# A change to a kernel

A Trainium2 kernel in raw Bass. Each change is traced through the code before it is run; then its result is given, and at the end why.

## The inputs

From the reference program:

~~~python
D_MODEL = 1024
BATCH = 1
SEQ = 512
DEPTH = 1
CHUNK = 64
Q_BLOCK = 128
ROPE_THETA = 10000.0
NORM_EPS = 1e-6
DA_HEADS = 4
DA_QK_DIM = 64
DA_V_DIM = 2 * DA_QK_DIM
DA_WIDTH = DA_HEADS * DA_V_DIM
HG_HEADS = 4
HG_DIM = 128
HG_WIDTH = HG_HEADS * HG_DIM
RW_HEADS = 8
RW_DIM = 64
RW_WIDTH = RW_HEADS * RW_DIM
RW_DECAY_LORA = 64
RW_A_LORA = 64
RW_V_LORA = 32
RW_GATE_LORA = 128
RW_GN_EPS = 64e-5
RW_COLS = (RW_WIDTH, RW_WIDTH, RW_WIDTH, RW_DECAY_LORA, RW_A_LORA, RW_GATE_LORA)
RW_SHIFT_WIDTH = sum(RW_COLS)
RW_SPLIT_IDX = tuple(np.cumsum(RW_COLS)[:-1].tolist())
N_BRANCHES = 3
FFN_HIDDEN = -(-8 * D_MODEL // (3 * 256)) * 256
ADA_WIDTH = 6 * D_MODEL
COL_SIZES = (
    2 * DA_HEADS * DA_QK_DIM, 2 * DA_HEADS * DA_QK_DIM, DA_WIDTH,
    HG_WIDTH, HG_WIDTH, HG_WIDTH, HG_WIDTH,
    RW_SHIFT_WIDTH,
    N_BRANCHES * D_MODEL,
)
IN_COLS = sum(COL_SIZES)
SPLIT_IDX = tuple(np.cumsum(COL_SIZES)[:-1].tolist())
~~~

The reference program's inputs, by name, type and shape:

~~~text
x: float32 [1, 512, 1024]
c: float32 [1, 1024]
positions: int32 [1, 512]
ada_w: float32 [1, 1024, 6144]
ada_b: float32 [1, 6144]
norm_mix_w: float32 [1, 1024]
norm_ffn_w: float32 [1, 1024]
w_in: float32 [1, 1024, 8448]
da_lambda: float32 [1, 4, 64]
da_subln_w: float32 [1, 128]
hg_lb: float32 [1, 512]
hg_norm_w: float32 [1, 128]
rw_mu: float32 [1, 1792]
rw_w0: float32 [1, 512]
rw_w2: float32 [1, 64, 512]
rw_a0: float32 [1, 512]
rw_a2: float32 [1, 64, 512]
rw_g2: float32 [1, 128, 512]
rw_k_k: float32 [1, 512]
rw_k_a: float32 [1, 512]
rw_r_k: float32 [1, 8, 64]
rw_gn_w: float32 [1, 512]
rw_gn_b: float32 [1, 512]
rw_v0: float32 [0, 512]
rw_v1: float32 [0, 512, 32]
rw_v2: float32 [0, 32, 512]
w_branch_a: float32 [1, 512, 1024]
w_branch_b: float32 [1, 512, 1024]
w_branch_c: float32 [1, 512, 1024]
w_out: float32 [1, 1024, 1024]
ffn_w_in: float32 [1, 1024, 5632]
ffn_w_out: float32 [1, 2816, 1024]
final_norm_w: float32 [1024]
~~~

## The kernel

This version passes the check below. Parts that the changes do not touch are left out, as marked.

~~~python
from contextlib import ExitStack
import concourse.bass as bass
from concourse import mybir
F32 = mybir.dt.float32
F32R = mybir.dt.float32r
U8 = mybir.dt.uint8
I32 = mybir.dt.int32
ALU = mybir.AluOpType
ACT = mybir.ActivationFunctionType
AX_X = mybir.AxisListType.X
P = 128
D = 1024
T = 512
KC = D // P
TB = T // P
# ... lines 16 to 23 left out
LEVELS = 7
RW_LEVELS = 6
# ... lines 26 to 33 left out
EARLY = [
    [("rw lora", 2), ("rw kk", 2), ("rw kn", 4)] + [(("rw sums", n), 4) for n in range(3)]
    + [("rw pro", 2)] + [(("rw lev", i), 1) for i in range(1, RW_LEVELS - 1)]
# ... lines 37 to 39 left out
    [(("hg z", 0), 2), (("hg z", 1), 2)] + [(("hg sc", lev), 1) for lev in range(1, LEVELS + 1)]
    + [("hg past", 2), ("hg left", 1)] + [(("hg tok", c), 1) for c in range(TB)] + [("hg ss", 2), ("hg end", 0)],
# ... lines 42 to 73 left out
def panel_stream(w_in, ada_w, wbr, w_out, f_in, f_out):
    def stationary(w, col, kc=KC):
        return w.rearrange("(k p) n -> p k n", p=P)[:, 0:kc, col:col + 256]
    def moving(w, half, col):
        return w.rearrange("(k p) n -> p k n", p=P)[:, 4 * half:4 * half + 4, col:col + 512]
# ... lines 79 to 124 left out
def bank_plan():
# ... lines 126 to 157 left out
    def inverse_start(n):
# ... lines 159 to 161 left out
        for ab in range(2):
            for g in range(2):
                b.add("rw sc", n, ab, g)
# ... lines 165 to 214 left out
    for lev in range(LEVELS):
        for half in range(2):
            b.add("hg sc", lev, half)
# ... lines 218 to 258 left out
        for which in range(2):
# ... lines 260 to 282 left out
def build(nc, x, ada_w, w_in, wba, wbb, wbc, w_out, f_in, f_out, w2, a2, g2,
# ... lines 284 to 286 left out
    with ExitStack() as ctx:
# ... lines 288 to 311 left out
        def at(name, kb, shape, dt=F32):
            n = 2 if dt == U8 else 4
            for extent in shape[1:]:
                n *= extent
            assert kb * 1024 + n <= size, (name, kb + n / 1024, size / 1024)
            return nc.alloc_sbuf_tensor_at(name, shape, dt, offset=base + int(kb * 1024))
# ... lines 318 to 328 left out
        gate_lo = at("gate_lo", 56, [P, T])
        bonus = at("bonus", 58, [8, T])
        lora_w = at("lora_w", 60, [P, 2, T])
        lora_in = at("lora_in", 64, [P, T])
        u_prev = at("u_prev", 66, [P, 2, T + 1])
        decay = at("decay", 72, [P, 4, T])
        shifted = at("shifted", 80, [P, 32, 65])
        cum = at("cum", 88.125, [P, 4, T])
        squares = at("squares", 0, [P, 4, T])
        kfac = at("kfac", 8, [P, 4, T])
        restart = at("restart", 8, [P, T])
        AR = at("AR", 0, [P, 4, 8, 2, 64])
        BK = at("BK", 72, [P, 4, 8, 2, 64])
        X = at("X", 16, [P, 8, 64])
        LX = at("LX", 18, [P, 8, 64])
        XT = [at("XT0", 20, [P, 8, 64]), at("XT1", 22, [P, 8, 64])]
        UV = [[at(f"UV{p}{ab}", 24 + 4 * p + 2 * ab, [P, T]) for ab in range(2)] for p in range(2)]
        SC = [[at(f"SC{p}{ab}", 40 + 8 * p + 4 * ab, [P, 8, P]) for ab in range(2)] for p in range(2)]
        KBtok = [at(f"KBtok{ab}", 88.25 + 2 * ab, [P, T]) for ab in range(2)]
        rhs_u = at("rhs_u", 92.25, [P, 2, 256])
        M = at("M", 94.25, [P, 4, 64])
        epi = at("epi", 48, [P, 4, T])
        epi2 = at("epi2", 72, [P, 4, T])
        ob_hi = at("ob_hi", 16, [P, 4, T], F32R)
        ob_lo = at("ob_lo", 24, [P, 4, T], F32R)
        Z = at("Z", 40, [P, 4, T])
        Hb = at("Hb", 24, [P, 4, T])
        Hq = at("Hq", 32, [P, 4, T])
        Hg = at("Hg", 16, [P, 4, T])
        Hk = at("Hk", 48, [P, 4, T])
        Hv = at("Hv", 56, [P, TB, T])
# ... lines 360 to 366 stand in the diff
        oa_hi = at("oa_hi", 32, [P, 4, T], F32R)
        oa_lo = at("oa_lo", 40, [P, 4, T], F32R)
        qk = at("qk", 48, [P, 2, 4, T])
        v_tok = at("v_tok", 64, [P, TB, T])
        cos_sin = at("cos_sin", 92, [P, 2, T])
        rot = at("rot", 76, [P, 4, T])
        prob = at("prob", 72, [P, 3, 2, T])
        probT = [at("probT0", 84, [P, T]), at("probT1", 90, [P, T])]
        turns = at("turns", 70, [P, T])
        pos_i = at("pos_i", 70, [P, T], I32)
        ang = at("ang", 64, [P, 3, T])
        att = at("att", 86, [P, T])
        att2 = at("att2", 88, [P, T])
        lam_in = at("lam_in", 95.25, [P, 256])
        sg = [at("sg0", 0, [P, 3, 2, T])[:, :, :, :], at("sg1", 48, [P, 3, 2, T])[:, :, :, :]]
        sg += [nc.alloc_sbuf_tensor_at(f"sg{2 + n}", [P, 3, 2, T], F32, offset=place)[:, :, :, :] for n, place in enumerate(h_place)]
        br = [at("br0", 12, [P, 2, T])[:, :, :], at("br1", 72, [P, 2, T])[:, :, :]]
        br += [nc.alloc_sbuf_tensor_at(f"br{2 + n}", [P, 2, T], F32, offset=place + 12 * 1024)[:, :, :]
               for n, place in enumerate(h_place)]
        mg_hi = at("mg_hi", 60, [P, KC, T], F32R)
        mg_lo = at("mg_lo", 76, [P, KC, T], F32R)
        mg = at("mg", 92, [P, 2, T])
        spare_hi = at("spare_hi", 36, [P, 2048], F32R)
        spare_lo = at("spare_lo", 44, [P, 2048], F32R)
        x1 = at("x1", 0, [P, TB, D])
        x1_norm = at("x1_norm", 16, [P, TB, D])
        h_tmp2 = at("h_tmp2", 32, [P, 2, T])
        hid = at("hid", 16, [P, FFN // P, T])
        d_hi = at("d_hi", 60, [P, 4, T], F32R)
        d_lo = at("d_lo", 68, [P, 4, T], F32R)
        f_tmp = at("f_tmp", 76, [P, 2, T])
# ... lines 398 to 401 left out
        bank_free = [ctx.enter_context(nc.semaphore(f"bank{b}_free")) for b in range(BANKS)]
        raw_loaded = [ctx.enter_context(nc.semaphore(f"raw{s}_loaded")) for s in range(RAW)]
        def sem(name):
            return ctx.enter_context(nc.semaphore(name))
        s_act_step = sem("act_step")
        s_ada_step = sem("ada_step")
        s_angles = sem("angles")
        s_c_act = sem("c_act")
        s_constants_in = sem("constants_in")
        s_cos_sin = sem("cos_sin")
        s_d_hi = sem("d_hi")
        s_d_lo = sem("d_lo")
        s_da_hi = sem("da_hi")
        s_da_lo = sem("da_lo")
        s_da_out = sem("da_out")
        s_da_p = sem("da_p")
        s_da_rstd = sem("da_rstd")
        s_da_sq = sem("da_sq")
        s_down_k = sem("down_k")
        s_dve_step = sem("dve_step")
        s_ffn_sig = sem("ffn_sig")
        s_rms = sem("rms")
        s_rstd = sem("rstd")
        s_final_weight_in = sem("final_weight_in")
        s_gate_bias_in = sem("gate_bias_in")
        s_gmul = sem("gmul")
        s_h_hi = sem("h_hi")
        s_h_lo = sem("h_lo")
        s_hg_e_b = sem("hg_e_b")
        s_hg_e_last = sem("hg_e_last")
# ... lines 432 to 438 stand in the diff
        s_hg_q_b = sem("hg_q_b")
        s_hg_state = sem("hg_state")
        s_hg_lev = sem("hg_lev")
        s_hg_ln = sem("hg_ln")
        s_hg_ls_less_z = sem("hg_ls_less_z")
        s_hg_out = sem("hg_out")
        s_hg_rel = sem("hg_rel")
        s_hg_rstd = sem("hg_rstd")
        s_hg_split = sem("hg_split")
        s_hg_sq = sem("hg_sq")
        s_lam_dot = sem("lam_dot")
        s_lam_exp = sem("lam_exp")
        s_lambda_in = sem("lambda_in")
        s_lora_in = sem("lora_in")
        s_masks = sem("masks")
        s_masks_in = sem("masks_in")
        s_max = sem("max")
        s_merged = sem("merged")
        s_mg_hi = sem("mg_hi")
        s_mg_sum = sem("mg_sum")
        s_normed = sem("normed")
        s_panel_hi = sem("panel_hi")
        s_panel_taken = sem("panel_taken")
        s_panel_used = sem("panel_used")
        s_positions_in = sem("positions_in")
        s_roped = sem("roped")
        s_rw_e_bk = sem("rw_e_bk")
        s_rw_e_r = sem("rw_e_r")
        s_rw_factor = sem("rw_factor")
        s_rw_recip = sem("rw_recip")
# ... lines 469 to 498 left out
        def up(semaphore):
            counts[semaphore.name] = counts.get(semaphore.name, 0) + 1
            return counts[semaphore.name]
        def bank_of(*use):
            return psum[plan.of[use][0]]
        def full(*use):
            bank, k = plan.of[use]
            return bank_full[bank], k + 1
# ... lines 507 to 548 left out
        SS, RSTD, OM_MU, OM_KA, BLAST, HLAST, MX, RS, LR, NLAM, SUBW, NB, SUM, FAC = (
            0, 4, 8, 22, 42, 74, 90, 96, 98, 100, 101, 104, 110, 116)
        def col(k, n=1):
            return small[:, k:k + n]
        def blk16(k):
            return small[:, k:k + 16]
        HALF = (slice(0, 64), slice(64, 128))
# ... lines 556 to 560 left out
        def halves(tile, s):
            return tile[:, :, :].rearrange("p a (n s) -> p (a n) s", s=2 * s)
# ... lines 563 to 576 left out
        def _(pool):
            for tb in range(TB):
                pool.dma_start(x_in[:, tb, :], x[tb * P:tb * P + P, :]).then_inc(s_x_in[tb], 16)
            pool.wait_ge(s_panel_taken, 7)
            pool.dma_start(lev_f32[:, :, :], levels.rearrange("p (l c) -> p l c", c=64)).then_inc(s_masks_in, 16)
            def gate_bias(g):
                pool.dma_start(gate_row[:, g, :], gate_b[3 * D * g + 2 * D:3 * D * g + 3 * D].rearrange(
                    "(a n) -> a n", a=1).to_broadcast([P, D])).then_inc(s_gate_bias_in, 16)
            gate_bias(0)
            pool.dma_start(lora_w[0:64, 0, :], w2).then_inc(s_lora_in, 16)
            pool.dma_start(lora_w[64:128, 0, :], a2).then_inc(s_lora_in, 16)
            pool.dma_start(lora_w[:, 1, :], g2).then_inc(s_lora_in, 16)
            pool.wait_ge(s_masks_in, 16)
            nc.gpsimd.tensor_copy(lev64[:, :, :], lev_f32[:, :, :]).then_inc(s_masks, 1)
            pool.wait_ge(s_masks, up(s_masks))
            pool.wait_ge(s_rw_state, 1)
            pool.dma_start(pos_i[:, :], positions.rearrange("(a n) -> a n", a=1).to_broadcast([P, T])
                           ).then_inc(s_positions_in, 16)
            pool.dma_start(lam_in[:, :], lam.rearrange("(a n) -> a n", a=1).to_broadcast([P, 256])
                           ).then_inc(s_lambda_in, 16)
            def reload(dst, u, n, arrived):
                pool.wait_ge(*spilled(u + n - 2))
                pool.wait_ge(*spilled(u + n - 1))
                pool.dma_start(dst, early_out[u:u + n].rearrange("u p t -> p u t")).then_inc(arrived, 16)
            for c in range(PAIRS):
                if c >= 2:
                    pool.wait_ge(*full("rw o", c - 2))
                for ab in range(2):
                    nc.gpsimd.memset(UV[c % 2][ab][HALF[1 - ab], :], 0.0).then_inc(s_rw_zero, 1)
                    pool.wait_ge(s_rw_zero, up(s_rw_zero))
            pool.wait_ge(*full("rw o", PAIRS - 1))
            reload(Z[:, :, :], E_Z, 4, s_z_in)
# ... lines 609 to 615 stand in the diff
                if ready:
                    pool.wait_ge(*full(*ready))
                reload(br[j], E_RW + 2 * j, 2, s_branch_in[j])
                reload(sg[j].rearrange("p g m t -> p (g m) t"), e_gates(j), 6, s_gates_in[j])
            gate_bias(1)
            pool.wait_ge(s_mg_sum, 2)
            pool.dma_start(x1[:, :, :], x.rearrange("(b p) d -> p b d", p=P)).then_inc(s_x_again, 16)
            pool.wait_ge(s_x1_ready, 2 * TB)
            pool.dma_start(final_row[:, :], final_w.rearrange("(a n) -> a n", a=1).to_broadcast([P, D])
                           ).then_inc(s_final_weight_in, 16)
            for tb in range(TB):
                pool.wait_ge(s_y_ready, tb + 1)
                pool.dma_start(out[tb * P:tb * P + P, :], y[:, tb, :]).then_inc(s_stored, 16)
            pool.wait_ge(s_stored, 16 * TB)
        @block.scalar
        def _(act):
            do = nc.scalar.activation
            split_next = [0]
            def split_hi():
                m = split_next[0]
                split_next[0] += 1
                if m >= len(weights):
                    return
                src = loaded(act, weights[m])
                if freed_by[m] is not None:
                    slot_released(act, freed_by[m])
                elif m == len(weights) - 1:
                    act.wait_ge(*full("ffn", FFN // 256 - 1, 1, 1))
                do(hi_slots[slots[m]][:, 0:src.shape[1]], src, ACT.Copy).then_inc(s_panel_hi, 1)
                act.wait_ge(s_panel_hi, up(s_panel_hi))
            evicted = [0]
# ... lines 647 to 660 left out
            def norm(k, tb, src, dst):
# ... lines 662 to 665 left out
                do(dst[:, tb, :], src[:, tb, :], ACT.Square, accum_out=col(SS + tb)).then_inc(s_act_step, 1)
                act.wait_ge(s_act_step, up(s_act_step))
                do(col(RSTD + tb), col(SS + tb), ACT.Sqrt, scale=1.0 / D, bias=cst[:, C_EPS:C_EPS + 1])\
# ... lines 669 to 671 left out
                do(dst[:, tb, :], src[:, tb, :], ACT.Copy, scale=col(RSTD + tb)).then_inc(s_normed, 1)
                act.wait_ge(s_normed, up(s_normed))
            def first_h(kc):
# ... lines 675 to 678 left out
                do(h_tmp[:, kc % 2, :], bank_of("h", 0, kc)[:, :], ACT.Identity, scale=gmul[:, 0, kc:kc + 1],
                   bias=ada_cols[:, kc:kc + 1]).then_inc(free_sem("h", 0, kc), 1)
# ... lines 681 to 683 left out
            def second_h(n):
                q, kc = divmod(n, KC)
                if second_by_act(n):
# ... lines 687 to 690 left out
                    do(second_ring(n), bank_of("h", 1, q, kc)[:, 0:256], ACT.Identity, scale=gmul[:, 1, kc:kc + 1],
                       bias=ada_cols[:, 24 + kc:24 + kc + 1]).then_inc(free_sem("h", 1, q, kc), 1)
# ... lines 693 to 704 left out
            for n in range(7):
                split_hi()
                for b in (2 * n, 2 * n + 1):
# ... lines 708 to 713 left out
                    do(u_prev[:, b % 2, 1:T + 1], ps[:, :], ACT.Copy, scale=vc[:, V_MU + b:V_MU + b + 1])\
# ... lines 715 to 722 left out
            for c in range(4):
                act.wait_ge(*full("rw w", c))
                ps = bank_of("rw w", c)
                do(decay[:, c, :], ps[:, :], ACT.Sigmoid, bias=vc[:, V_W0 + c:V_W0 + c + 1]).then_inc(free_sem("rw w", c), 1)
                act.wait_ge(*freed("rw w", c))
            act.wait_ge(s_rw_k_k, 4)
            for c in range(4):
                act.wait_ge(*full("rw a", c))
                ps = bank_of("rw a", c)
                do(B[:, c, :], ps[:, :], ACT.Sigmoid, bias=vc[:, V_A0 + c:V_A0 + c + 1]).then_inc(free_sem("rw a", c), 1)
# ... lines 733 to 741 left out
            do(shifted[:, :, 1:65], chunks(cum), ACT.Exp, scale=-DECAY).then_inc(s_rw_e_r, 1)
            act.wait_ge(s_rw_e_r, up(s_rw_e_r))
            do(col(FAC, 32), chunks(cum)[:, :, 63], ACT.Exp, scale=-DECAY).then_inc(s_rw_factor, 1)
            act.wait_ge(s_rw_factor, up(s_rw_factor))
            do(cum[:, :, :], cum[:, :, :], ACT.Exp, scale=DECAY).then_inc(s_rw_e_bk, 1)
# ... lines 747 to 756 left out
            def take_first(n):
                for g in range(2):
                    act.wait_ge(*full("rw n", n, g))
                    ps = bank_of("rw n", n, g)
                    do(LX[:, 4 * g:4 * g + 4, :], by_chunk(ps[:, 0:256]), ACT.Copy, scale=-1.0)\
# ... lines 762 to 771 left out
            def take_r(c, ab):
                new = HALF[1 - ab]
                for g in range(2):
                    act.wait_ge(*full("rw r", c, ab, g))
                    ps = bank_of("rw r", c, ab, g)
                    do(rhs_u[new, g, :], ps[new, 0:256], ACT.Copy, scale=-1.0).then_inc(free_sem("rw r", c, ab, g), 1)
# ... lines 778 to 791 left out
            for i in range(1, RW_LEVELS):
                take_t(0, i)
                if i < RW_LEVELS - 1:
                    early(("rw lev", i))
            for c in range(PAIRS - 1):
                if c == 2:
                    act.wait_ge(s_lam_dot, 2)
                    do(col(LR, 2), col(LR, 2), ACT.Exp).then_inc(s_lam_exp, 1)
# ... lines 800 to 827 left out
            early(("rw fin", 4))
            take_o(c)
            act.wait_ge(s_angles, 2)
            do(cos_sin[:, :, :], ang[:, 0:2, :], ACT.Sin).then_inc(s_cos_sin, 1)
            act.wait_ge(s_cos_sin, up(s_cos_sin))
            early("rw mean")
            early("rw var")
            act.wait_ge(*freed("rw mean", 3))
            do(chunks(epi), O, ACT.Square).then_inc(s_rw_sq, 1)
            act.wait_ge(s_rw_sq, up(s_rw_sq))
            for c in range(4):
                act.wait_ge(*full("rw var", c))
                ps = bank_of("rw var", c)
                do(epi[:, c, :], ps[:, :], ACT.Ln, scale=1.0 / 64, bias=cst[:, C_GEPS:C_GEPS + 1])\
                    .then_inc(free_sem("rw var", c), 1)
                act.wait_ge(*freed("rw var", c))
            do(epi[:, :, :], epi[:, :, :], ACT.Exp, scale=-0.5).then_inc(s_rw_rstd, 1)
            act.wait_ge(s_rw_rstd, up(s_rw_rstd))
            early("rw g")
            early("rw past")
            act.wait_ge(*freed("rw g", 3))
            do(oc_hi[:, :, :], epi2[:, :, :], ACT.Copy).then_inc(s_rw_hi, 1)
            act.wait_ge(s_rw_hi, up(s_rw_hi))
            early("rw end")
            act.wait_ge(s_rw_split, 1)
            split_hi()
            act.wait_ge(s_z_in, 16)
            do(q_lev[:, :, :], Z[:, :, :], ACT.Abs).then_inc(s_act_step, 1)
            act.wait_ge(s_act_step, up(s_act_step))
            do(q_lev[:, :, :], q_lev[:, :, :], ACT.Exp, scale=-1.0).then_inc(s_act_step, 1)
            act.wait_ge(s_act_step, up(s_act_step))
# ... lines 859 to 865 stand in the diff
                act.wait_ge(*full("hg v", tb))
                ps = bank_of("hg v", tb)
                do(Hv[:, tb, :], ps[:, :], ACT.Copy).then_inc(free_sem("hg v", tb), 1)
                act.wait_ge(*freed("hg v", tb))
            early(("hg z", 0))
            early(("hg z", 1))
            act.wait_ge(s_hg_in, 16)
            do(Hg[:, :, :], Hg[:, :, :], ACT.Silu).then_inc(s_hg_silu, 1)
            act.wait_ge(s_hg_silu, up(s_hg_silu))
            act.wait_ge(s_hg_last, 1)
# ... lines 876 to 898 stand in the diff
                act.wait_ge(s_hg_near, up(s_hg_near))
            do(ST[HALF[1], :, :, 0:64].rearrange("p c h t -> p (c h) t"),
               bcast(cst[HALF[1], C_ONES:C_ONES + 64].unsqueeze(1), 64, 16, 64), ACT.Copy, scale=0.0).then_inc(s_hg_near, 1)
            act.wait_ge(s_hg_near, up(s_hg_near))
            for half in range(2):
                act.wait_ge(*full("hg x", half))
                ps = bank_of("hg x", half)
                do(ST[HALF[0], 2 * half:2 * half + 2, :, 64:128], ps[HALF[0], :].rearrange("p (c h t) -> p c h t", c=2, h=4),
                   ACT.Copy).then_inc(free_sem("hg x", half), 1)
                act.wait_ge(*freed("hg x", half))
            early("hg past")
            early("hg left")
            for c in range(TB - 1):
                act.wait_ge(*full("hg tok", c))
                do(k_tok[:, c, :], bank_of("hg tok", c)[:, :], ACT.Copy).then_inc(free_sem("hg tok", c), 1)
                act.wait_ge(*freed("hg tok", c))
            early(("hg tok", 0))
            early(("hg tok", 1))
            for c in range(TB):
                if c == 2:
                    early(("hg tok", 2))
                act.wait_ge(*full("hg o", c))
                ps = bank_of("hg o", c)
                do(q_lev[:, :, c * P:c * P + P], ps[:, :].rearrange("p (h t) -> p h t", h=4), ACT.Copy)\
                    .then_inc(free_sem("hg o", c), 1)
                act.wait_ge(*freed("hg o", c))
            early(("hg tok", 3))
            do(k_lev[:, :, :], q_lev[:, :, :], ACT.Square).then_inc(s_hg_sq, 1)
            act.wait_ge(s_hg_sq, up(s_hg_sq))
            early("hg ss")
            for h in range(4):
                act.wait_ge(*full("hg ss", h))
                ps = bank_of("hg ss", h)
                do(Z[:, h, :], ps[:, :], ACT.Ln, scale=1.0 / P, bias=cst[:, C_EPS:C_EPS + 1])\
# ... lines 933 to 935 left out
            do(Z[:, :, :], Z[:, :, :], ACT.Exp, scale=-0.5).then_inc(s_hg_rstd, 1)
# ... lines 937 to 948 left out
            for t_ in range(4 * TB + 5):
                n = (t_ % TB + 1) * P
                h = t_ // 4 - 1
                if t_ < 4 * TB:
                    for m in range(2):
# ... lines 954 to 957 left out
                        do(prob[:, t_ % 3, m, 0:n], ps[:, 0:n], ACT.Exp, scale=0.125, bias=col(NB + 2 * (t_ % 3) + m),
                           accum_out=col(SUM + 2 * (t_ % 3) + m)).then_inc(free_sem("da s", t_, m), 1)
# ... lines 960 to 977 left out
                elif h >= 0 and t_ % 4 == 2:
                    act.wait_ge(*full("da ss", h))
                    ps = bank_of("da ss", h)
                    do(att2[:, :], ps[:, :], ACT.Ln, scale=1.0 / P, bias=cst[:, C_EPS:C_EPS + 1])\
                        .then_inc(free_sem("da ss", h), 1)
                    act.wait_ge(*freed("da ss", h))
                    do(att2[:, :], att2[:, :], ACT.Exp, scale=-0.5).then_inc(s_da_rstd, 1)
# ... lines 985 to 1039 left out
            for tb in range(TB):
                act.wait_ge(s_x2_ready, 2 * tb + 2)
                do(y[:, tb, :], x1[:, tb, :], ACT.Square, accum_out=col(SS + tb)).then_inc(s_act_step, 1)
                act.wait_ge(s_act_step, up(s_act_step))
                do(col(RSTD + tb), col(SS + tb), ACT.Sqrt, scale=1.0 / D, bias=cst[:, C_EPS:C_EPS + 1])\
# ... lines 1045 to 1048 left out
        def _(dve):
            v = nc.vector
            stream_next, split_next, taken = [0], [0], [0]
            def tt(out_, a, b, op):
                return v.tensor_tensor(out_, a, b, op)
# ... lines 1054 to 1089 left out
            def take_panel():
# ... lines 1091 to 1098 left out
                tt(lo_slots[slots[m]][:, 0:n], src, hi_slots[slots[m]][:, 0:n].bitcast(F32), ALU.subtract)\
# ... lines 1100 to 1110 left out
            def row_rstd(k, tb):
                dve.wait_ge(s_rms, TB * k + tb + 1)
                v.reciprocal(col(RSTD + tb), col(RSTD + tb)).then_inc(s_rstd, 1)
# ... lines 1114 to 1119 left out
            def first_low(kc):
                dve.wait_ge(s_h_hi, kc + 1)
                tt(hlo[:, kc, :], h_tmp[:, kc % 2, :], hhi[:, kc, :].bitcast(F32), ALU.subtract).then_inc(s_h_lo, 1)
                dve.wait_ge(s_h_lo, up(s_h_lo))
            def second_scaled(n):
                q, kc = divmod(n, KC)
# ... lines 1126 to 1132 left out
            def second_low(n):
                dve.wait_ge(s_h_hi, 8 + n + 1)
                tt(second_half(hlo, n), second_ring(n), second_half(hhi, n).bitcast(F32), ALU.subtract).then_inc(s_h_lo, 1)
# ... lines 1136 to 1140 left out
            ts(col(OM_MU, 14), vc[:, V_MU:V_MU + 14], -1.0, ALU.mult, 1.0, ALU.add).then_inc(s_dve_step, 1)
            dve.wait_ge(s_dve_step, up(s_dve_step))
            ts(col(OM_KA, 4), vc[:, V_KA:V_KA + 4], -1.0, ALU.mult, 1.0, ALU.add).then_inc(s_dve_step, 1)
            dve.wait_ge(s_dve_step, up(s_dve_step))
            ts(col(SUBW), vc[:, V_SUB:V_SUB + 1], 1.0 - LAM_INIT, ALU.mult).then_inc(s_dve_step, 1)
# ... lines 1146 to 1169 left out
            for n in range(7):
                take_panel()
                for b in (2 * n, 2 * n + 1):
# ... lines 1173 to 1176 left out
                    stt(dst, ps[:, :], col(OM_MU + b), u_prev[:, b % 2, 0:T], ALU.mult, ALU.add)\
# ... lines 1178 to 1201 left out
            for c in range(4):
                dve.wait_ge(*freed("rw a", c))
                ts(kfac[:, c, :], B[:, c, :], vc[:, V_KA + c:V_KA + c + 1], ALU.mult, col(OM_KA + c), ALU.add)\
# ... lines 1205 to 1250 left out
            def angles(x_):
# ... lines 1252 to 1263 left out
                ts(turns[:, :], turns[:, :], ROUND, ALU.subtract).then_inc(s_dve_step, 1)
# ... lines 1265 to 1276 left out
            fac = col(FAC, 32).rearrange("p (a c) -> p a c", c=8)
            def begin_inverse(n):
# ... lines 1279 to 1282 left out
                for ab in range(2):
                    for g in range(2):
                        dve.wait_ge(*full("rw sc", n, ab, g))
                        ps = bank_of("rw sc", n, ab, g)
                        mask = cst[:, C_MASK + P * ab:C_MASK + P * ab + P]
                        tt(SC[n % 2][ab][:, 4 * g:4 * g + 4, :], four(ps[:, :]), bcast(mask.unsqueeze(1), P, 4, P), ALU.mult)\
                            .then_inc(free_sem("rw sc", n, ab, g), 1)
                        dve.wait_ge(*freed("rw sc", n, ab, g))
# ... lines 1291 to 1318 left out
            for i in range(1, RW_LEVELS):
                level(0, i)
                if i < RW_LEVELS - 1:
                    early(("rw lev", i))
            for c in range(PAIRS - 1):
# ... lines 1324 to 1326 left out
                elif c == 1:
                    angles(0)
                    dve.wait_ge(s_lambda_in, 16)
                    for x_ in range(2):
# ... lines 1331 to 1333 left out
                        v.reduce_sum(col(LR + x_), pair[:, 0, :], AX_X).then_inc(s_lam_dot, 1)
# ... lines 1335 to 1346 left out
            stt(col(NLAM), col(LR + 1), -LAM_INIT, col(LR), ALU.add, ALU.subtract).then_inc(s_dve_step, 1)
# ... lines 1348 to 1360 left out
                dve.wait_ge(*full("rw mean", c))
                ps = bank_of("rw mean", c)
                stt(o_rows(c), by_chunk(ps[:, :]), -1.0 / 64, o_rows(c), ALU.mult, ALU.add).then_inc(free_sem("rw mean", c), 1)
                dve.wait_ge(*freed("rw mean", c))
            for c in range(4):
                dve.wait_ge(*full("rw bv", c))
                ps = bank_of("rw bv", c)
                tt(epi2[:, c, :], V[:, c, :], ps[:, :], ALU.mult).then_inc(free_sem("rw bv", c), 1)
                dve.wait_ge(*freed("rw bv", c))
            early("rw var")
            dve.wait_ge(s_rw_rstd, 1)
            tt(O, O, chunks(epi), ALU.mult).then_inc(s_dve_step, 1)
            dve.wait_ge(s_dve_step, up(s_dve_step))
            for c in range(4):
                ts(o_rows(c), o_rows(c), vc[:, V_GNW + c:V_GNW + c + 1], ALU.mult, vc[:, V_GNB + c:V_GNB + c + 1], ALU.add)\
                    .then_inc(s_dve_step, 1)
                dve.wait_ge(s_dve_step, up(s_dve_step))
            early("rw g")
            early("rw past")
            tt(O, O, chunks(epi2), ALU.add).then_inc(s_dve_step, 1)
            dve.wait_ge(s_dve_step, up(s_dve_step))
            for c in range(4):
                dve.wait_ge(*full("rw g", c))
                ps = bank_of("rw g", c)
                tt(by_chunk(epi2[:, c, :]), o_rows(c), by_chunk(ps[:, :]), ALU.mult).then_inc(free_sem("rw g", c), 1)
                dve.wait_ge(*freed("rw g", c))
            dve.wait_ge(s_rw_hi, 1)
            tt(oc_lo[:, :, :], epi2[:, :, :], oc_hi[:, :, :].bitcast(F32), ALU.subtract).then_inc(s_rw_split, 1)
            dve.wait_ge(s_rw_split, up(s_rw_split))
            early("rw end")
            take_panel()
# ... lines 1392 to 1398 stand in the diff
            v.memset(again, 1.0).then_inc(s_dve_step, 1)
            dve.wait_ge(s_dve_step, up(s_dve_step))
            v.memset(again.rearrange("p (c t) -> p c t", c=TB)[:, :, 0:1], 0.0).then_inc(s_dve_step, 1)
            dve.wait_ge(s_dve_step, up(s_dve_step))
# ... lines 1403 to 1408 stand in the diff
            v.tensor_copy(blk16(BLAST), blk16(HLAST)).then_inc(s_hg_last, 1)
            dve.wait_ge(s_hg_last, up(s_hg_last))
            v.memset(near[:, :, :, :], 0.0).then_inc(s_dve_step, 1)
            dve.wait_ge(s_dve_step, up(s_dve_step))
            def rel(i):
# ... lines 1414 to 1422 stand in the diff
                for half in range(2):
                    dve.wait_ge(*full("hg sc", lev, half))
                    v.copy_predicated(near[:, 2 * half:2 * half + 2, :, :].rearrange("p c h t -> p (c h) t"), mask,
                                      by_chunk(bank_of("hg sc", lev, half)[:, :])).then_inc(free_sem("hg sc", lev, half), 1)
                    dve.wait_ge(*freed("hg sc", lev, half))
            for i in range(LEVELS):
                s = 1 << i
# ... lines 1430 to 1449 stand in the diff
            early("hg past")
            early("hg left")
            early(("hg tok", 0))
            dve.wait_ge(s_hg_e_last, 1)
            for c in range(TB - 1):
                dve.wait_ge(*full("hg s", c))
                ps = bank_of("hg s", c)
                if c == 0:
                    v.tensor_copy(Hs[:, 1, :, :], four(ps[:, :])).then_inc(free_sem("hg s", c), 1)
                    dve.wait_ge(*freed("hg s", c))
                else:
                    for h in range(4):
                        stt(Hs[:, c + 1, h, :], Hs[:, c, h, :], col(HLAST + TB * h + c), ps[:, h * P:h * P + P], ALU.mult, ALU.add)\
                            .then_inc(free_sem("hg s", c) if h == 3 else s_dve_step, 1)
                        if h < 3:
                            dve.wait_ge(s_dve_step, up(s_dve_step))
                    dve.wait_ge(*freed("hg s", c))
            early(("hg tok", 1))
            early(("hg tok", 2))
            early(("hg tok", TB - 1))
            early("hg ss")
            early("hg end")
            take_panel()
            dve.wait_ge(s_hg_rstd, 1)
            dve.wait_ge(s_hg_silu, 1)
            for h in range(4):
                tt(q_lev[:, h, :], q_lev[:, h, :], Z[:, h, :], ALU.mult).then_inc(s_dve_step, 1)
                dve.wait_ge(s_dve_step, up(s_dve_step))
                stt(q_lev[:, h, :], q_lev[:, h, :], vc[:, V_HGN:V_HGN + 1], Hg[:, h, :], ALU.mult, ALU.mult)\
                    .then_inc(s_hg_out, 1)
                dve.wait_ge(s_hg_out, up(s_hg_out))
            for h in range(4):
                dve.wait_ge(s_hg_hi, h + 1)
                tt(ob_lo[:, h, :], q_lev[:, h, :], ob_hi[:, h, :].bitcast(F32), ALU.subtract)\
# ... lines 1484 to 1496 left out
            for t_ in range(4 * TB + 5):
                if t_ < 4 * TB:
                    n, nb = (t_ % TB + 1) * P, NB + 2 * (t_ % 3)
                    for m in range(2):
                        dve.wait_ge(*full("da s", t_, m))
                        v.reduce_max(col(MX + m), bank_of("da s", t_, m)[:, 0:n], AX_X).then_inc(s_dve_step, 1)
                        dve.wait_ge(s_dve_step, up(s_dve_step))
                        ts(col(nb + m), col(MX + m), -0.125, ALU.mult).then_inc(s_max, 1)
                        dve.wait_ge(s_max, up(s_max))
                if 1 <= t_ <= 4 * TB:
# ... lines 1507 to 1509 left out
                    v.reciprocal(col(RS, 2), col(SUM + 2 * r, 2)).then_inc(s_dve_step, 1)
                    dve.wait_ge(s_dve_step, up(s_dve_step))
                    tt(col(LR), col(RS + 1), col(NLAM), ALU.mult).then_inc(s_dve_step, 1)
                    dve.wait_ge(s_dve_step, up(s_dve_step))
                    p0, p1 = prob[:, r, 0, 0:n], prob[:, r, 1, 0:n]
                    ts(p0, p0, col(RS), ALU.mult).then_inc(s_dve_step, 1)
                    dve.wait_ge(s_dve_step, up(s_dve_step))
                    stt(p0, p1, col(LR), p0, ALU.mult, ALU.add).then_inc(s_da_p, 1)
# ... lines 1518 to 1521 left out
                if h >= 0 and t_ % 4 == 3:
                    dve.wait_ge(s_da_rstd, h + 1)
                    stt(att[:, :], att[:, :], col(SUBW), att2[:, :], ALU.mult, ALU.mult).then_inc(s_da_out, 1)
                    dve.wait_ge(s_da_out, up(s_da_out))
                h = t_ // 4 - 2
                if h >= 0 and t_ % 4 == 0:
                    dve.wait_ge(s_da_hi, h + 1)
                    tt(oa_lo[:, h, :], att[:, :], oa_hi[:, h, :].bitcast(F32), ALU.subtract).then_inc(s_da_lo, 1)
# ... lines 1530 to 1538 left out
            for j in range(4):
# ... lines 1540 to 1557 left out
                for m in range(2):
                    dve.wait_ge(s_mg_hi, 2 * j + m + 1)
                    tt(mg_lo[:, 2 * j + m, :], mg[:, m, :], mg_hi[:, 2 * j + m, :].bitcast(F32), ALU.subtract)\
# ... lines 1561 to 1612 left out
            for j in range(FFN // 256):
                for k in range(2):
                    kk = 2 * j + k
                    dve.wait_ge(s_d_hi, kk + 1)
                    tt(d_lo[:, kk % 4, :], hid[:, kk, :], d_hi[:, kk % 4, :].bitcast(F32), ALU.subtract)\
# ... lines 1618 to 1621 left out
            for tb in range(TB):
# ... lines 1623 to 1631 left out
                stt(y[:, tb, :], x1[:, tb, :], col(RSTD + tb), final_row[:, :], ALU.mult, ALU.mult)\
# ... lines 1633 to 1635 left out
        def _(pe):
# ... lines 1637 to 1670 left out
            def moving_units(xs, uses, between=None, past_block=None):
                tiles = [begin(*u) for u in uses]
                for half in range(2):
                    slot = next_panel()
                    for tb, ps in enumerate(tiles):
                        for k in range(4):
                            kk, cols_ = 4 * half + k, slice(T * k, T * k + T)
                            toks = slice(tb * P, tb * P + P)
                            last = split3(ps[:, :], (xs[0][:, kk, toks], xs[1][:, kk, toks]),
# ... lines 1680 to 1779 left out
            def start_inverse(n):
# ... lines 1781 to 1792 left out
                for ab in range(2):
                    ps = [begin("rw sc", n, ab, g) for g in range(2)]
                    for hl in range(4):
                        for g in range(2):
                            last = mm(ps[g][:, P * hl:P * hl + P], rows64(BK, g, hl, 2 * n + ab), rows64(AR, g, hl, 2 * n + ab))
                            if hl == 3:
                                end(last, "rw sc", n, ab, g)
# ... lines 1800 to 1833 left out
            def read_state(c, ab):
                new, uv, sc = HALF[1 - ab], UV[c % 2][ab], SC[c % 2][ab]
                for g in range(2):
                    pe.wait_ge(*freed("rw sc", c, ab, g))
# ... lines 1838 to 1840 left out
                for g in range(2):
                    for hl in range(4):
                        mm(ps[g][new, 64 * hl:64 * hl + 64], sc[:, 4 * g + hl, 0:64], uv[:, head_cols(hl, g)], hl == 0, False)
# ... lines 1844 to 1886 left out
            for i in range(1, RW_LEVELS):
                level_t(0, i)
                level_p(0, i)
                if i < RW_LEVELS - 1:
                    early(("rw lev", i))
# ... lines 1892 to 1931 left out
            new_values(c, 1)
            late_ada()
            early(("rw fin", 4))
            late_ada()
            pe.wait_ge(*freed("rw u", c, 1))
            out_chunk(c, 1)
            early("rw mean")
            pe.wait_ge(*freed("rw o", PAIRS - 1))
            for c in range(4):
                ps = begin("rw mean", c)
                end(mm(by_chunk(ps[:, :]), pair_ones, o_rows(c)), "rw mean", c)
            for c in range(4):
                ps = begin("rw bv", c)
                end(mm(ps[:, :], cst[0:8, C_SELT + P * c:C_SELT + P * c + P], bonus[:, :]), "rw bv", c)
            early("rw var")
            pe.wait_ge(s_rw_sq, 1)
            for c in range(4):
                ps = begin("rw var", c)
                end(mm(ps[:, :], pair_ones, epi[:, c, :]), "rw var", c)
            pe.wait_ge(s_rw_lora, 2)
            for c in range(4):
                ps = begin("rw g", c)
                end(mm(ps[:, :], lora_w[:, 1, c * P:c * P + P], gate_lo[:, :]), "rw g", c)
            early("rw g")
            early("rw past")
            moving_units(h_in, [("hg v", tb) for tb in range(TB)])
            early(("hg z", 0))
            early(("hg z", 1))
            pe.wait_ge(s_hg_key, 1)
            for lev in range(LEVELS):
# ... lines 1962 to 1967 stand in the diff
                for half in range(2):
                    ps = begin("hg sc", lev, half)
                    for c in range(2):
                        for h in range(4):
                            for ab, rows in enumerate(HALF):
                                toks = slice((4 * half + 2 * c + ab) * 64, (4 * half + 2 * c + ab) * 64 + 64)
                                last = mm(ps[rows, 256 * c + 64 * h:256 * c + 64 * h + 64], k_[:, h, toks], q[:, h, toks])
# ... lines 1975 to 1980 stand in the diff
                    for h in range(4):
                        t0 = (2 * half + c) * P
                        last = mm(ps[HALF[0], 256 * c + 64 * h:256 * c + 64 * h + 64], k_lev[:, h, t0:t0 + 64],
                                  q_lev[:, h, t0 + 64:t0 + P])
# ... lines 1985 to 1991 stand in the diff
                    last = t.transpose(ps[:, h * P:h * P + P], Hk[:, h, c * P:c * P + P], ident)
                end(last, "hg tok", c)
            early(("hg tok", 0))
            for c in range(TB - 1):
                pe.wait_ge(*freed("hg tok", c))
                ps = begin("hg s", c)
                for h in range(4):
                    last = mm(ps[:, h * P:h * P + P], k_tok[:, c, h * P:h * P + P], Hv[:, c, h * P:h * P + P])
                end(last, "hg s", c)
            early(("hg tok", 1))
            pe.wait_ge(s_hg_near, 3)
            for half in range(2):
                pe.wait_ge(*freed("hg x", half))
            pe.wait_ge(s_hg_q_b, 1)
            for c in range(TB):
                if c == 2:
                    early(("hg tok", 2))
                if c:
                    pe.wait_ge(*freed("hg s", c - 1))
                ps = begin("hg o", c)
                for h in range(4):
                    o, v_ = ps[:, h * P:h * P + P], Hv[:, c, h * P:h * P + P]
                    last = mm(o, v_, ST[:, c, h, :], True, c == 0)
                    if c:
                        last = mm(o, Hs[:, c, h, :], Hq[:, h, c * P:c * P + P], False, True)
                end(last, "hg o", c)
            early(("hg tok", 3))
            early("hg ss")
            pe.wait_ge(s_hg_sq, 1)
            for h in range(4):
                ps = begin("hg ss", h)
                end(mm(ps[:, :], ones, k_lev[:, h, :]), "hg ss", h)
# ... lines 2024 to 2033 left out
            def scores(t_):
                h, i = divmod(t_, TB)
# ... lines 2036 to 2044 left out
            for t_ in range(4 * TB + 3):
# ... lines 2046 to 2053 left out
                if 1 <= t_ <= 4 * TB:
                    h, i = divmod(t_ - 1, TB)
# ... lines 2056 to 2076 left out
            for half in range(2):
                slot = next_panel()
                for tb, ps in enumerate(tiles):
                    for k in range(4):
                        kk, cols_, toks = 4 * half + k, slice(T * k, T * k + T), slice(tb * P, tb * P + P)
                        if tb == 0:
                            pe.wait_ge(s_merged, kk + 1)
                        last = split3(ps[:, :], (mg_hi[:, kk, toks], mg_lo[:, kk, toks]),
# ... lines 2085 to 2090 left out
            for tb in range(TB):
# ... lines 2092 to 2094 left out
                for kk in range(KC):
                    slot, cols_, toks = out_slots[kk // 4], slice(T * (kk % 4), T * (kk % 4) + T), slice(tb * P, tb * P + P)
                    last = split3(ps[:, :], (mg_hi[:, kk, toks], mg_lo[:, kk, toks]),
# ... lines 2098 to 2102 left out
            def first_units(q, kcs):
                toks = slice(256 * q, 256 * q + 256)
                for kc in kcs:
                    pe.wait_ge(s_h_lo, 8 + 8 * q + kc + 1)
                    for m, ps in enumerate(first):
                        at_ = slice(256 * kc + P * m, 256 * kc + P * m + P)
                        last = split3(ps[:, toks], (hi_slots[slot][:, at_], lo_slots[slot][:, at_]),
                                      (hhi[:, kc, toks], hlo[:, kc, toks]), kc == 0, kc == KC - 1)
# ... lines 2111 to 2126 left out
            def down(slot, kk, tb, n):
                toks, col0 = slice(tb * P, tb * P + P), D * (kk % 2) + T * n
                return split3(tiles[tb][n][:, :], (d_hi[:, kk % 4, toks], d_lo[:, kk % 4, toks]),
# ... lines 2130 to 2145 left out
def constants():
# ... lines 2147 to 2173 left out
    lev = np.zeros((P, 2 * RW_LEVELS + 1, 64), np.float32)
    i64 = i % 64
    for n in range(RW_LEVELS):
        s = 1 << n
        same = i64[:, None] // (2 * s) == j[None, :] // (2 * s)
        lev[:, 2 * n, :] = same & (i64[:, None] % (2 * s) >= s) & (j[None, :] % (2 * s) < s)
        lev[:, 2 * n + 1, :] = same & (i64[:, None] % (2 * s) < s) & (j[None, :] % (2 * s) >= s)
    lev[:, 2 * RW_LEVELS, :] = i64[:, None] == j[None, :]
    return c, lev.reshape(P, -1)
# ... lines 2183 to 2207 left out
~~~

## The check

Each version is built for the chip and then run in the instruction-level simulator with its race detector on. The run must end, and the outputs must be finite and agree with the reference within bounds. A version can fail by a data race, a semaphore race, a deadlock, NaN or inf, wrong values, a read of memory that it has not written, or a refusal by the build. The simulator fills memory that was never written with NaN and refuses most reads of bytes that still belong to an earlier tile.

## Change 1, to the kernel above

~~~diff
--- before.py
+++ after.py
@@ -360,7 +360,7 @@
         q_lev = at("q_lev", 64, [P, 4, T])
         k_lev = at("k_lev", 72, [P, 4, T])
         ST = at("ST", 80, [P, TB, 4, P])
-        left = at("left", 80, [P, 4, T])
+        U = at("U", 80, [P, 4, T])
         near = at("near", 88, [P, TB, 4, 64])
         Hs = at("Hs", 24, [P, TB, 4, P])
         k_tok = at("k_tok", 72, [P, TB, T])
@@ -432,7 +432,6 @@
         s_hg_e_left = sem("hg_e_left")
         s_hg_e_rel = sem("hg_e_rel")
         s_hg_hi = sem("hg_hi")
-        s_hg_k_left = sem("hg_k_left")
         s_hg_key = sem("hg_key")
         s_hg_last = sem("hg_last")
         s_hg_near = sem("hg_near")
@@ -609,7 +608,7 @@
             reload(Hg[:, :, :], E_HG, 4, s_hg_in)
             pool.wait_ge(*freed("rw bv", 3))
             reload(Hq[:, :, :], E_HQ, 4, s_hq_in)
-            pool.wait_ge(s_hg_k_left, 1)
+            pool.wait_ge(s_hg_e_left, 4 * (TB - 1))
             pool.wait_ge(*full("hg o", TB - 1))
             reload(qk[:, :, :, :].rearrange("p a h t -> p (a h) t"), E_QK, 8, s_qk_in)
             for j, ready in enumerate((("early", E_RW + 7), ("da pt", 4 * TB - 1), ("early", N_EARLY - 1), None)):
@@ -859,7 +858,7 @@
             do(q_lev[:, :, :], q_lev[:, :, :], ACT.Ln, bias=1.0).then_inc(s_hg_ln, 1)
             act.wait_ge(s_hg_ln, up(s_hg_ln))
             act.wait_ge(s_hg_ls_less_z, 1)
-            do(Hk[:, :, :], Hk[:, :, :], ACT.Exp).then_inc(s_hg_key, 1)
+            do(Hk[:, :, :], U[:, :, :], ACT.Exp).then_inc(s_hg_key, 1)
             act.wait_ge(s_hg_key, up(s_hg_key))
             split_hi()
             for tb in range(TB):
@@ -876,23 +875,22 @@
             do(blk16(HLAST), blk16(HLAST), ACT.Exp).then_inc(s_hg_e_last, 1)
             act.wait_ge(s_hg_e_last, up(s_hg_e_last))
             for i in range(LEVELS):
-                z = halves(Z, 1 << i)
+                z, k = halves(Z, 1 << i), halves(k_lev, 1 << i)
                 act.wait_ge(s_hg_rel, 2 * i + 1)
-                do(z[:, :, :1 << i], z[:, :, :1 << i], ACT.Exp).then_inc(s_hg_e_rel, 1)
+                do(z[:, :, 1 << i:], z[:, :, 1 << i:], ACT.Exp).then_inc(s_hg_e_rel, 1)
                 act.wait_ge(s_hg_e_rel, up(s_hg_e_rel))
                 act.wait_ge(s_hg_rel, 2 * i + 2)
-                do(z[:, :, 1 << i:], z[:, :, 1 << i:], ACT.Exp).then_inc(s_hg_e_rel, 1)
+                act.wait_ge(*full("hg sc", i, 1))
+                do(k[:, :, :1 << i], z[:, :, :1 << i], ACT.Exp).then_inc(s_hg_e_rel, 1)
                 act.wait_ge(s_hg_e_rel, up(s_hg_e_rel))
-                for c in range(TB) if i < 4 else ():
+                for h, c in [divmod(n, TB - 1) for n in range(2 * i - 2, 2 * i)] if i else ():
                     toks = slice(c * P, c * P + P)
-                    do(left[:, i, toks], Hb[:, i, toks], ACT.Exp, scale=-1.0, bias=col(BLAST + TB * i + c))\
-                        .then_inc(s_hg_e_left, 1)
+                    do(Hk[:, h, toks], U[:, h, toks], ACT.Exp, bias=col(BLAST + TB * h + c)).then_inc(s_hg_e_left, 1)
                     act.wait_ge(s_hg_e_left, up(s_hg_e_left))
                 early(("hg sc", i + 1))
             act.wait_ge(s_hg_lev, LEVELS)
             do(Z[:, :, :], Hb[:, :, :], ACT.Exp).then_inc(s_hg_e_b, 1)
             act.wait_ge(s_hg_e_b, up(s_hg_e_b))
-            act.wait_ge(s_hg_k_left, 1)
             act.wait_ge(*freed("hg sc", LEVELS - 1, 1))
             for ab, rows in enumerate(HALF):
                 do(ST[rows, :, :, 64 * ab:64 * ab + 64], near[rows, :, :, :], ACT.Copy).then_inc(s_hg_near, 1)
@@ -1392,7 +1390,7 @@
             dve.wait_ge(s_hg_ln, 1)
             stt(k_lev[:, :, :], Z[:, :, :], 0.0, q_lev[:, :, :], ALU.min, ALU.subtract).then_inc(s_dve_step, 1)
             dve.wait_ge(s_dve_step, up(s_dve_step))
-            tt(Hk[:, :, :], k_lev[:, :, :], Z[:, :, :], ALU.subtract).then_inc(s_hg_ls_less_z, 1)
+            tt(U[:, :, :], k_lev[:, :, :], Z[:, :, :], ALU.subtract).then_inc(s_hg_ls_less_z, 1)
             dve.wait_ge(s_hg_ls_less_z, up(s_hg_ls_less_z))
             take_panel()
             again = q_lev[:, 0, :]
@@ -1403,6 +1401,9 @@
             for h in range(4):
                 v.tensor_tensor_scan(Hb[:, h, :], again, k_lev[:, h, :], 0.0, ALU.mult, ALU.add).then_inc(s_dve_step, 1)
                 dve.wait_ge(s_dve_step, up(s_dve_step))
+            dve.wait_ge(s_hg_key, 1)
+            tt(U[:, :, :], U[:, :, :], Hb[:, :, :], ALU.subtract).then_inc(s_dve_step, 1)
+            dve.wait_ge(s_dve_step, up(s_dve_step))
             early(("hg z", 0))
             v.tensor_copy(blk16(HLAST), blocks(Hb)[:, :, P - 1]).then_inc(s_dve_step, 1)
             dve.wait_ge(s_dve_step, up(s_dve_step))
@@ -1414,9 +1415,11 @@
                 s = 1 << i
                 hb, z = halves(Hb, s), halves(Z, s)
                 middle = bcast(hb[:, :, s - 1:s], P, 1024 // s, s)
-                tt(z[:, :, :s], middle, hb[:, :, :s], ALU.subtract).then_inc(s_hg_rel, 1)
+                if i:
+                    dve.wait_ge(s_hg_e_rel, 2 * i)
+                tt(z[:, :, s:], hb[:, :, s:], middle, ALU.subtract).then_inc(s_hg_rel, 1)
                 dve.wait_ge(s_hg_rel, up(s_hg_rel))
-                tt(z[:, :, s:], hb[:, :, s:], middle, ALU.subtract).then_inc(s_hg_rel, 1)
+                tt(z[:, :, :s], middle, halves(U, s)[:, :, :s], ALU.add).then_inc(s_hg_rel, 1)
                 dve.wait_ge(s_hg_rel, up(s_hg_rel))
             def gather(lev, row):
                 mask = bcast(lev64[:, row, :].unsqueeze(1), P, 8, 64)
@@ -1430,20 +1433,13 @@
                 rel(i)
                 if i == 0:
                     early(("hg z", 1))
-                    dve.wait_ge(s_hg_key, 1)
                 gather(i, 2 * (i - 1) + 1 if i else 2 * RW_LEVELS)
-                z, q, k = halves(Z, s), halves(Hq, s), halves(Hk, s)
+                z, q = halves(Z, s), halves(Hq, s)
                 dve.wait_ge(s_hg_e_rel, 2 * i + 1)
-                tt(halves(k_lev, s)[:, :, :s], k[:, :, :s], z[:, :, :s], ALU.mult).then_inc(s_dve_step, 1)
-                dve.wait_ge(s_dve_step, up(s_dve_step))
-                dve.wait_ge(s_hg_e_rel, 2 * i + 2)
                 dve.wait_ge(s_hq_in, 16)
                 tt(halves(q_lev, s)[:, :, s:], q[:, :, s:], z[:, :, s:], ALU.mult).then_inc(s_hg_lev, 1)
                 dve.wait_ge(s_hg_lev, up(s_hg_lev))
                 early(("hg sc", i + 1))
-            dve.wait_ge(s_hg_e_left, 16)
-            tt(Hk[:, :, :], Hk[:, :, :], left[:, :, :], ALU.mult).then_inc(s_hg_k_left, 1)
-            dve.wait_ge(s_hg_k_left, up(s_hg_k_left))
             dve.wait_ge(s_hg_e_b, 1)
             tt(Hq[:, :, :], Hq[:, :, :], Z[:, :, :], ALU.mult).then_inc(s_hg_q_b, 1)
             dve.wait_ge(s_hg_q_b, up(s_hg_q_b))
@@ -1962,6 +1958,7 @@
                 if lev:
                     early(("hg sc", lev))
                     pe.wait_ge(s_hg_lev, lev)
+                    pe.wait_ge(s_hg_e_rel, 2 * lev)
                 else:
                     pe.wait_ge(s_hq_in, 16)
                 q, k_ = (q_lev, k_lev) if lev else (Hq, Hk)
@@ -1975,6 +1972,7 @@
                     end(last, "hg sc", lev, half)
             early(("hg sc", LEVELS))
             pe.wait_ge(s_hg_lev, LEVELS)
+            pe.wait_ge(s_hg_e_rel, 2 * LEVELS)
             for half in range(2):
                 ps = begin("hg x", half)
                 for c in range(2):
@@ -1985,7 +1983,7 @@
                 end(last, "hg x", half)
             early("hg past")
             early("hg left")
-            pe.wait_ge(s_hg_k_left, 1)
+            pe.wait_ge(s_hg_e_left, 4 * (TB - 1))
             for c in range(TB - 1):
                 ps = begin("hg tok", c)
                 for h in range(4):
~~~

### Trace

1. The diff, in order.
   - Tiles: `left` becomes `U`, same place (80 KiB, 8 KiB long).
   - Semaphores: `s_hg_k_left` is removed.
   - Pool: the `qk` reload now waits for `s_hg_e_left` at 12.
   - ACT key: `Hk` = Exp of `U`, no longer in place.
   - ACT levels: the upper half of `Z` is exponentiated first; Exp of the lower half goes to `k_lev` after a wait on "hg sc"; 12 Exps write `Hk` from `U`; a `k_left` wait goes.
   - DVE: the subtraction writes `U`; after the scan `U` has `Hb` subtracted; `rel` order is swapped and gains an `e_rel` wait; the key multiply and the `left` multiply go.
   - PE: new waits on `s_hg_e_rel` per level and before "hg x"; "hg tok" waits for `e_left` 12.

2. `U` at 80..88 KiB: does its earlier first write hit live bytes? Printed tenants are `BK` (72..88), `shifted` (80..88.125), and later `rot`, `prob`, `probT0`, `att`, `mg_lo`, `ST`. The write follows `s_hg_ln`, which follows ACT's `s_z_in`, which follows pool's wait on `full("rw o", PAIRS - 1)`. PE's `BK` matmuls precede that in program order, and the Trainium skill (TensorE page) says matmuls complete in order. `shifted` was filled before the chunk work. Lines 318 to 328 and the placement of `O` are left out, but DVE's own last read of `O` precedes here with a wait. `ST` is next: ACT writes it after the levels (step 9).

3. `Hk` at 48..56 KiB: who writes before the first read? Now ACT, by `do(Hk, U, Exp)` after `s_hg_ls_less_z`. The earlier tenant `epi` was last read by DVE in `tt(O, O, chunks(epi))`, before DVE's increment. PE's read in "rw var" was covered by ACT's own `full("rw var", c)` waits. First reader is PE at lev 0, after `s_hg_key` 1. That order holds.

4. `U` second write: `dve.wait_ge(s_hg_key, 1)` precedes `tt(U, U, Hb, subtract)`, so ACT's read of the old `U` is complete. Can this wait hang? ACT increments `s_hg_key` after `s_hg_ls_less_z`, which DVE has already raised; ACT's `split_hi` comes after the key. DVE's `take_panel` between them wants nothing later than that `split_hi`, on the printed order. No cycle is shown. The value is log k − b, the in-chunk cumulative sum.

5. The algebra. Old lower factor: key·exp(mid − b). New: exp(mid + log k − b), identical. Both mid − b for earlier tokens and log k are nonpositive, so nothing overflows. Old `left`: key·exp(blast − b); new: Exp of `U` with bias `BLAST + TB*h + c`, and `BLAST` is laid out head-major with TB entries per head, as the old index `TB * i + c` had it. Equal.

6. The `divmod` loop by hand. i = 0: empty. i = 1: n = 0, 1 gives (h 0, c 0), (0, 1). i = 2: n = 2, 3 gives (0, 2), (1, 0). i = 6: n = 10, 11 gives (3, 1), (3, 2). Total 12 = 4·(TB − 1), which the pool and PE wait for. Is block c = 3 missed? The transposes in "hg tok" run only for `range(TB - 1)`, so columns 384..511 are not read scaled. Closed.

   Does the first overwrite at i = 1 meet PE's lev 0 read of `Hk`? At i = 0 ACT passed `full("hg sc", 0, 1)`, the end of PE's lev 0, so the read is over. DVE no longer reads `Hk`.

7. Level loop, three trips.
   - i = 0: `rel(0)` writes upper `Z` (rel 1), lower `Z` (rel 2). ACT exps upper (e_rel 1), waits rel 2 and `full("hg sc", 0, 1)`, writes lower `k_lev` (e_rel 2). Last DVE read of `k_lev` was the scan, before `s_hg_last`. DVE: gather(0), wait e_rel 1, write upper `q_lev`, lev 1.
   - i = 3: DVE waits e_rel 6, so ACT has read all of level 2's `Z`; DVE's own product was waited on. rel 7, 8. ACT writes `k_lev` only after `full("hg sc", 3, 1)`, and PE's lev 3 is precisely the reader of the level 2 operands. DVE writes `q_lev` after gather(3) has waited on both halves of that score.
   - i = 6: e_rel 12 before `rel`; rel 13, 14; e_rel 13, 14; `full("hg sc", 6, 1)` guards the last overwrite. "hg x" waits lev 7 and e_rel 14.
   
   PE at lev waits `s_hg_lev` lev and `s_hg_e_rel` 2·lev: both operands written. While ACT exps the upper half, DVE writes the lower half: disjoint bytes. ACT's lower Exp is followed by DVE's overwrite only behind the e_rel wait. Stale halves of `k_lev` and `q_lev` are written earlier with finite values and are dropped by the masks.

8. Does the new ACT wait on PE close a cycle? PE lev i needs lev i, e_rel 2i, its banks and `early(("hg sc", i))`. ACT and DVE both did their `early(("hg sc", i))` at the end of trip i − 1, before the wait. For i = 0 PE needs `s_hq_in`; its pool reload needs "rw bv" freed and spills. The spill code is left out; PE must itself load `Hq` before any later early unit, so `Hq`'s units lie earlier in PE's order. The "hg sc" i − 1 banks are freed by gather(i − 1). DVE's e_rel 2i wait leans on ACT trip i − 1, which leans on PE lev i − 1, already gathered. No cycle appears.

9. Removed `k_left` waits. ACT's `ST` writes over `U`: ACT's own reads were each waited on (`e_rel`, `e_left`), and DVE's last `U` read in `rel(6)` precedes lev 7, which ACT waits for. `near` is complete by `freed("hg sc", 6, 1)`. DVE's `Hs` over `Hb`: ACT's only remaining `Hb` reader is `e_b`, and DVE waits for it. Pool's `qk` over `Hk` and `Hv`: e_left 12 covers ACT's writes, `full("hg o", 3)` covers PE's reads. `k_tok` over `k_lev`: written after `full("hg tok", c)`, which follows "hg x" on PE. Each is covered.

10. Legality: the new operands are fp32 SBUF tiles starting at partition 0, `U` shares the shape of `Z`, and both `tt` inputs start in the same quadrant, as the Trainium skill (Vector page) asks.

11. Weighing: no fault was met. The riskiest new access is ACT overwriting `k_lev` while PE may read the previous level; `act.wait_ge(*full("hg sc", i, 1))` closes it, with PE's `s_hg_e_rel` wait in the other direction. What remains open is only hidden spill code and placements. The forecast is a pass.

Verdict before the run: it passes the check (chance of passing: 88 in 100).

### Result

The version passed the check. It also gave the right result on a Trainium2 chip.

## Why change 1 passed

A near version failed with a data race:

~~~text
RaceCondition: Single-core race (core 0)
WRITE(Z_93) without proper synchronization with prior op READ(Z_93) which is Activation instruction #233, but this WRITE is only synchronized with Activation instructions through #232.
Prior Instruction I-1151 : ACT Activation wait:S[bank3_full]>=41 out=[dt.float32@k_lev_100_set:[[2048, 128], [4, 512], [1, 2]]] in=[dt.float32@Z_93_set:[[2048, 128], [4, 512], [1, 2]], 0, 1, 0] func=ActivationFunctionType.Exp  update:S[hg_e_rel]++1
[cut]
~~~

From that version to this one:

~~~diff
--- before.py
+++ after.py
@@ -1416,8 +1416,8 @@
                 hb, z = halves(Hb, s), halves(Z, s)
                 middle = bcast(hb[:, :, s - 1:s], P, 1024 // s, s)
+                if i:
+                    dve.wait_ge(s_hg_e_rel, 2 * i)
                 tt(z[:, :, s:], hb[:, :, s:], middle, ALU.subtract).then_inc(s_hg_rel, 1)
                 dve.wait_ge(s_hg_rel, up(s_hg_rel))
-                if i:
-                    dve.wait_ge(s_hg_e_rel, 2 * i)
                 tt(z[:, :, :s], middle, halves(U, s)[:, :, :s], ALU.add).then_inc(s_hg_rel, 1)
                 dve.wait_ge(s_hg_rel, up(s_hg_rel))
~~~

The easiest place to break was the reuse of `Z` between levels. Before the change, each DVE trip ended behind `dve.wait_ge(s_hg_e_rel, 2 * i + 2)`, so both Exps of the level were over before the next `rel`. The change drops that wait; DVE's product now waits only for `2 * i + 1`, the upper Exp. The lower Exp, which reads lower `Z` and writes `k_lev`, is covered by `if i: dve.wait_ge(s_hg_e_rel, 2 * i)` at the head of the `z` writes.

The near version had that wait one write later. Its message names ACT #233, reading `Z` as `[4, 512], [1, 2]`: the lower halves of level 1, columns 0 and 1 of every 4. DVE was ordered only through #232, which fits the wait for `s_hg_e_rel` 3 in trip 1. The unprotected write is not printed; likely it is the upper write of `rel(2)`, columns 4 to 7 of every 8, which meets the read at columns 4 and 5. Halves disjoint within one level overlap across levels. Here the wait for 4 precedes both writes.

The deciding rule is in the code and the message: a write must wait for the prior read on another engine. The Trainium skill also says engines synchronise only through semaphores. The chip run was right too.

The trace in hindsight. Step 7 decided it: "DVE waits e_rel 6, so ACT has read all of level 2's `Z`" is the guard whose later placement raced. No conclusion is false here, but some details are: step 9 cites `e_rel` for ACT's reads of `U`, which are the key Exp behind `s_hg_key` and the 12 Exps behind `s_hg_e_left`; and step 8 says PE loads `Hq`, while Pool's `reload` loads it and PE only waits for `s_hq_in`. Step 11 ranked the `k_lev` overwrite as riskiest; the near run shows `Z` reuse as the tested edge, which step 7 had already closed. Steps 2 and 8 rested partly on left-out lines: the placement of `O`, the spill code, and the inferred early place of `Hq`'s units. The pass settles those for the simulator, and the chip gave the right result. Recounted: 12 `s_hg_e_left` increments, 14 `s_hg_e_rel` increments, and the `divmod` pairs all agree.

To carry over. When an in-place stage becomes one that reads a shared scratch tile on another engine, check that the wait for that last read stands before the first of the next trip's writes, since halves that are disjoint within one level overlap at the next level's stride.
